# MLP input product widened over four PSUM banks with a vector-engine sum, layer loop unrolled, mask constants built later and per head

A Trainium2 kernel in raw Bass, reviewed for correctness before it was run.

## The reference

~~~python
import jax, jax.numpy as jnp
from jax import lax
import numpy as np
D_MODEL = 1024
BATCH = 1
SEQ = 256
DEPTH = 2
CHUNK = 64
Q_BLOCK = 128
RMS_EPS = 1e-6
ROPE_THETA = 10000.0
NEG_INF = -1e30
A_HEADS = 16
A_KV_HEADS = 2
A_GROUP = A_HEADS // A_KV_HEADS
A_HEAD_DIM = 64
A_WINDOW = 128
A_WIN_CHUNKS = A_WINDOW // CHUNK
B_HEADS = 8
B_Q_LORA = 384
B_KV_LORA = 256
B_NOPE = 64
B_ROPE = 32
B_V = 64
B_QK = B_NOPE + B_ROPE
D_FF = 4 * D_MODEL
IN_SPLITS = (A_HEADS * A_HEAD_DIM, A_KV_HEADS * A_HEAD_DIM, A_KV_HEADS * A_HEAD_DIM,
             B_Q_LORA, B_KV_LORA + B_ROPE, D_MODEL, D_MODEL)
IN_COLS = sum(IN_SPLITS)
IN_OFFSETS = tuple(int(v) for v in np.cumsum(IN_SPLITS)[:-1])
kernel_name = "hybrid_swa_sink_mla_gated_encoder"
def rms_norm(x, g):
    xf = x.astype(jnp.float32)
    y = xf * lax.rsqrt(jnp.mean(xf * xf, axis=-1, keepdims=True) + RMS_EPS)
    return (y * g.astype(jnp.float32)).astype(x.dtype)
def rope_angles(positions, dim):
    inv_freq = ROPE_THETA ** (-jnp.arange(0, dim, 2, dtype=jnp.float32) / dim)
    ang = positions.astype(jnp.float32)[..., None] * inv_freq
    return jnp.cos(ang), jnp.sin(ang)
def apply_rope(x, cos, sin):
    c = cos[:, :, None, :]
    s = sin[:, :, None, :]
    xf = x.astype(jnp.float32)
    x1, x2 = jnp.split(xf, 2, axis=-1)
    return jnp.concatenate([x1 * c - x2 * s, x2 * c + x1 * s], axis=-1).astype(x.dtype)
def swa_sink_attention(q, k, v, sinks):
    B, S = q.shape[:2]
    n_chunks = S // CHUNK
    qc = q.reshape(B, n_chunks, CHUNK, A_KV_HEADS, A_GROUP, A_HEAD_DIM)
    def band(t):
        tc = t.reshape(B, n_chunks, CHUNK, A_KV_HEADS, A_HEAD_DIM)
        tp = jnp.pad(tc, ((0, 0), (A_WIN_CHUNKS - 1, 0), (0, 0), (0, 0), (0, 0)))
        return jnp.concatenate([tp[:, j:j + n_chunks] for j in range(A_WIN_CHUNKS)], axis=2)
    kb = band(k)
    vb = band(v)
    key_chunk = (jnp.arange(n_chunks)[:, None] - (A_WIN_CHUNKS - 1)
                 + jnp.repeat(jnp.arange(A_WIN_CHUNKS), CHUNK)[None, :])
    valid = key_chunk >= 0
    scale = A_HEAD_DIM ** -0.5
    s = jnp.einsum('bcqkgd,bcskd->bckgqs', qc, kb).astype(jnp.float32) * scale
    s = jnp.where(valid[None, :, None, None, None, :], s, NEG_INF)
    sink = sinks.astype(jnp.float32).reshape(A_KV_HEADS, A_GROUP)[None, None, :, :, None, None]
    logits = jnp.concatenate([s, jnp.broadcast_to(sink, s.shape[:-1] + (1,))], axis=-1)
    p = jax.nn.softmax(logits, axis=-1)[..., :-1].astype(v.dtype)
    o = jnp.einsum('bckgqs,bcskd->bcqkgd', p, vb)
    return o.reshape(B, S, A_HEADS * A_HEAD_DIM)
def mla_attention(q, k, v):
    B, S = q.shape[:2]
    n_blocks = S // Q_BLOCK
    qb = q.reshape(B, n_blocks, Q_BLOCK, B_HEADS, B_QK).transpose(1, 0, 2, 3, 4)
    key_chunk = jnp.arange(S) // CHUNK
    scale = B_QK ** -0.5
    def block(args):
        qi, i = args
        s = jnp.einsum('bqhd,bkhd->bhqk', qi, k).astype(jnp.float32) * scale
        q_chunk = (i * Q_BLOCK + jnp.arange(Q_BLOCK)) // CHUNK
        mask = key_chunk[None, :] <= q_chunk[:, None]
        s = jnp.where(mask[None, None], s, NEG_INF)
        p = jax.nn.softmax(s, axis=-1).astype(v.dtype)
        return jnp.einsum('bhqk,bkhd->bqhd', p, v)
    o = lax.map(block, (qb, jnp.arange(n_blocks)))
    return o.transpose(1, 0, 2, 3, 4).reshape(B, S, B_HEADS * B_V)
def hybrid_layer(x, cos_a, sin_a, cos_b, sin_b, g_mix_pre, g_mix_post, g_mlp_pre, g_mlp_post,
                 w_in, b_gate, sinks, q_norm, kv_norm, w_uq, w_ukv, w_oa, w_ob, w_out,
                 w_mlp_in, w_mlp_out):
    B, S = x.shape[:2]
    u = rms_norm(x, g_mix_pre)
    proj = u @ w_in
    qa, ka, va, cq, ckv, ga, gb = jnp.split(proj, IN_OFFSETS, axis=-1)
    qa = apply_rope(qa.reshape(B, S, A_HEADS, A_HEAD_DIM), cos_a, sin_a)
    ka = apply_rope(ka.reshape(B, S, A_KV_HEADS, A_HEAD_DIM), cos_a, sin_a)
    va = va.reshape(B, S, A_KV_HEADS, A_HEAD_DIM)
    y_a = swa_sink_attention(qa, ka, va, sinks)
    cq = rms_norm(cq, q_norm)
    qb = (cq @ w_uq).reshape(B, S, B_HEADS, B_QK)
    q_nope, q_pe = jnp.split(qb, [B_NOPE], axis=-1)
    qb = jnp.concatenate([q_nope, apply_rope(q_pe, cos_b, sin_b)], axis=-1)
    c_kv, k_pe = jnp.split(ckv, [B_KV_LORA], axis=-1)
    c_kv = rms_norm(c_kv, kv_norm)
    kv = (c_kv @ w_ukv).reshape(B, S, B_HEADS, B_NOPE + B_V)
    k_nope, vb = jnp.split(kv, [B_NOPE], axis=-1)
    k_pe = apply_rope(k_pe[:, :, None, :], cos_b, sin_b)
    kb = jnp.concatenate([k_nope, jnp.broadcast_to(k_pe, (B, S, B_HEADS, B_ROPE))], axis=-1)
    y_b = mla_attention(qb, kb, vb)
    gate_a = jax.nn.sigmoid(ga + b_gate[0])
    gate_b = jax.nn.sigmoid(gb + b_gate[1])
    mixed = gate_a * (y_a @ w_oa) + gate_b * (y_b @ w_ob)
    x = x + rms_norm(mixed @ w_out, g_mix_post)
    h = rms_norm(x, g_mlp_pre)
    h = jnp.square(jax.nn.relu(h @ w_mlp_in)) @ w_mlp_out
    return x + rms_norm(h, g_mlp_post)
def setup_inputs(seed: int = 0) -> dict:
    key = jax.random.key(seed)
    ks = jax.random.split(key, 24)
    def w(k, shape, fan_in):
        return jax.random.normal(k, shape, jnp.float32) * fan_in ** -0.5
    def gain(k, n):
        return 1.0 + 0.05 * jax.random.normal(k, (DEPTH, n), jnp.float32)
    x = jax.random.normal(ks[0], (BATCH, SEQ, D_MODEL), jnp.float32)
    positions = jnp.broadcast_to(jnp.arange(SEQ, dtype=jnp.int32)[None, :], (BATCH, SEQ))
    return {
        "x": x,
        "positions": positions,
        "g_mix_pre": gain(ks[1], D_MODEL),
        "g_mix_post": gain(ks[2], D_MODEL),
        "g_mlp_pre": gain(ks[3], D_MODEL),
        "g_mlp_post": gain(ks[4], D_MODEL),
        "w_in": w(ks[5], (DEPTH, D_MODEL, IN_COLS), D_MODEL),
        "b_gate": 0.1 * jax.random.normal(ks[6], (DEPTH, 2, D_MODEL), jnp.float32),
        "sinks": 0.5 * jax.random.normal(ks[7], (DEPTH, A_HEADS), jnp.float32),
        "q_norm": gain(ks[8], B_Q_LORA),
        "kv_norm": gain(ks[9], B_KV_LORA),
        "w_uq": w(ks[10], (DEPTH, B_Q_LORA, B_HEADS * B_QK), B_Q_LORA),
        "w_ukv": w(ks[11], (DEPTH, B_KV_LORA, B_HEADS * (B_NOPE + B_V)), B_KV_LORA),
        "w_oa": w(ks[12], (DEPTH, A_HEADS * A_HEAD_DIM, D_MODEL), A_HEADS * A_HEAD_DIM),
        "w_ob": w(ks[13], (DEPTH, B_HEADS * B_V, D_MODEL), B_HEADS * B_V),
        "w_out": w(ks[14], (DEPTH, D_MODEL, D_MODEL), D_MODEL),
        "w_mlp_in": w(ks[15], (DEPTH, D_MODEL, D_FF), D_MODEL),
        "w_mlp_out": w(ks[16], (DEPTH, D_FF, D_MODEL), D_FF),
    }
def reference(x, positions, g_mix_pre, g_mix_post, g_mlp_pre, g_mlp_post, w_in, b_gate, sinks,
              q_norm, kv_norm, w_uq, w_ukv, w_oa, w_ob, w_out, w_mlp_in, w_mlp_out):
    cos_a, sin_a = rope_angles(positions, A_HEAD_DIM)
    cos_b, sin_b = rope_angles(positions, B_ROPE)
    for l in range(DEPTH):
        x = hybrid_layer(x, cos_a, sin_a, cos_b, sin_b,
                         g_mix_pre[l], g_mix_post[l], g_mlp_pre[l], g_mlp_post[l],
                         w_in[l], b_gate[l], sinks[l], q_norm[l], kv_norm[l],
                         w_uq[l], w_ukv[l], w_oa[l], w_ob[l], w_out[l],
                         w_mlp_in[l], w_mlp_out[l])
    return x
_drawn_inputs = setup_inputs
def setup_inputs(seed=0):
    import zlib
    import numpy as np
    out = dict(_drawn_inputs(seed))
    spreads = {}
    factors = {'sinks': 8.0}
    for name, (base, spread) in spreads.items():
        noise = np.random.default_rng([zlib.crc32(name.encode()), seed]).standard_normal(out[name].shape)
        drawn = base * np.exp(spread * noise) if base else spread * noise
        out[name] = __import__('jax').numpy.asarray(drawn.astype(out[name].dtype))
    for name, factor in factors.items():
        out[name] = (out[name] * factor).astype(out[name].dtype)
    return out
~~~

## The kernel before

This version passed the check below.

Parts that the change does not touch are left out, as marked.

~~~python
from contextlib import ExitStack
import concourse.bass as bass
import numpy as np
from concourse import mybir
F32 = mybir.dt.float32
F32R = mybir.dt.float32r
I32 = mybir.dt.int32
BF16 = mybir.dt.bfloat16
ALU = mybir.AluOpType
ACT = mybir.ActivationFunctionType
AX = mybir.AxisListType.X
P = 128
D = 1024
SEQ = 256
DEPTH = 2
CHUNK = 64
TT = SEQ // P
KD = D // P
EPS = 1e-6
THETA = 10000.0
NEG = -1e30
AH, AKV, AD = 16, 2, 64
AG = AH // AKV
BH, BQL, BKL, BN, BR, BV = 8, 384, 256, 64, 32, 64
BQK = BN + BR
DFF = 4 * D
COL = 512
KQ, KV = BQL // P, BKL // P
C_Q, C_KV, C_CQ = 0, AH * AD, AH * AD + 2 * AKV * AD
C_CKV = C_CQ + BQL
C_GATE = C_CKV + BKL + BR
SCALE_A = AD ** -0.5
SCALE_B = BQK ** -0.5
NCHUNK = SEQ // CHUNK
AK, BK = AD + P // CHUNK, BQK + NCHUNK
A_KEYS = (slice(0, P), slice(CHUNK, SEQ))
A_AT = (slice(0, P), slice(P, P + SEQ - CHUNK))
NGAIN = KD + KD + KQ + KV
G_PRE, G_MLP, G_QN, G_KVN = 0, KD, 2 * KD, 2 * KD + KQ
GAINS = ((G_PRE, KD), (G_MLP, KD), (G_QN, KQ), (G_KVN, KV))
LOADS = (
# ... lines 42 to 45 left out
NL = len(LOADS)
NP = 2 * NL
RAW = 4
RING = 4
MJ = DFF // COL
L_MLP = 32
L_LOOP = L_MLP + 6
LOOP_J = MJ - 3
assert NL == 64 and LOADS[L_MLP][0] == "mlp" and LOADS[L_MLP - 1][0] == "out"
def piece_rows(p):
    nk = LOADS[p // 2][1]
    cut = (nk + 1) // 2
    return (0, cut) if p % 2 == 0 else (cut, nk)
QUANTA = ([("A", 0, g, h, 4) for g in range(AKV) for h in (0, 4)]
          + [("A", 1, g, h, 2) for g in range(AKV) for h in (0, 2, 4, 6)]
          + [("B", 0, 0, h, 4) for h in (0, 4)] + [("B", 1, 0, h, 2) for h in (0, 2, 4, 6)])
NQ = len(QUANTA)
CONST_STEPS = 15
NSTEP = NQ + 2
P_STEP = 28
YLAST = [1, 3, 7, 11, 13, 17]
NY = len(YLAST)
EXTRA = {1: [("qA", 1, 0)], 3: [("qA", 1, 1)],
         4: [("qB", 0, 0)], 5: [("kB", 0, 0)], 6: [("qB", 0, 1), ("y", 0)], 7: [("kB", 0, 1)],
         8: [("qB", 1, 0), ("y", 1)], 9: [("qB", 1, 1)], 10: [("kB", 1, 0)], 11: [("kB", 1, 1)],
         12: [("y", 2)], 15: [("y", 3)], 18: [("y", 4)]}
def fill_order():
# ... lines 73 to 82 left out
FILLS = fill_order()
NF = len(FILLS)
FILL = {name: i for i, name in enumerate(FILLS)}
HI_KINDS = ("x", "cq", "ckv", "y", "mix", "xm", "h")
HI_FILL = {name: i for i, name in enumerate(f for f in FILLS if f[0] in HI_KINDS)}
NHI = len(HI_FILL)
assert NF % 2 == 0
PROJ = {n: i for i, n in enumerate(("kv", "q0", "q1", "uq0", "uq1", "ukv0", "ukv1"))}
POOL_ROPED = {n: i for i, n in enumerate(("kA", "kpe", "q", "qB"))}
GATED = {n: i for i, n in enumerate(("g0", "g1", "g2", "g3", "oa0", "ob0", "oa1", "ob1"))}
SUMS = {n: i for i, n in enumerate((s, t) for s in ("x", "cq", "ckv", "mixpost", "xm", "mlppost") for t in range(TT))}
NSUM = len(SUMS)
SUM_PARTS = [(n, h) for n in SUMS for h in range(2 if n[0] in ("mixpost", "mlppost") else 1)]
NPART = len(SUM_PARTS)
WIDTH = {"x": D, "cq": BQL, "ckv": BKL, "mixpost": D, "xm": D, "mlppost": D}
# ... lines 98 to 103 left out
class Steps:
    def __init__(self, eng, sem, per_layer=0, per_j=0):
        self.eng, self.sem, self.per_layer, self.per_j, self.n, self.pos = eng, sem, per_layer, per_j, 0, None
    def link(self, instruction):
        instruction.then_inc(self.sem, 1)
        self.n += 1
        self.eng.wait_ge(self.sem, self.n if self.pos is None else self.pos.count(self.per_layer, self.n, self.per_j))
def build(nc, x_d, pos_d, g_mix_pre, g_mix_post, g_mlp_pre, g_mlp_post, w_in, b_gate, sinks_d, q_norm,
          kv_norm, w_uq, w_ukv, w_oa, w_ob, w_out, w_mlp_in, w_mlp_out, out_d):
    ctx = ExitStack()
    with ctx:
        def sb(name, shape, dt=F32):
            return ctx.enter_context(nc.sbuf_tensor(name, shape, dt))
        def sem(name):
            return ctx.enter_context(nc.semaphore(name))
        raw = sb("raw", [P, RAW, 4 * COL])
        w_hi = sb("w_hi", [P, RING, 2 * COL], F32R)
        w_lo = sb("w_lo", [P, RING, 2 * COL], F32R)
        s1_hi = sb("s1_hi", [P, KD, SEQ], F32R)
        s1_lo = sb("s1_lo", [P, KD, SEQ], F32R)
        s2_hi = sb("s2_hi", [P, KD, SEQ], F32R)
        s2_lo = sb("s2_lo", [P, KD, SEQ], F32R)
        x = sb("x", [P, TT, D])
        tok = sb("tok", [P, TT, D])
        gate_a = sb("gate_a", [P, TT, D])
        gate_b = sb("gate_b", [P, TT, D])
        k_b = sb("k_b", [P, TT, BH * BQK])
        latent = sb("latent", [P, TT, BQL + BKL + BR])
        kv_a = sb("kv_a", [P, TT, 2 * AKV * AD])
# ... lines 133 to 167 left out
        acc = [ctx.enter_context(nc.psum_tensor(f"acc{i}", [P, COL], F32)) for i in range(4)]
        sc = [ctx.enter_context(nc.psum_tensor(f"sc{i}", [P, COL], F32)) for i in range(2)]
        tp = [ctx.enter_context(nc.psum_tensor(f"tp{i}", [P, COL], F32)) for i in range(2)]
# ... lines 171 to 188 left out
        sink_arg = sem("sink_arg")
        sink_exp = sem("sink_exp")
        probs_ready = sem("probs_ready")
        pv_done = sem("pv_done")
        y_out = sem("y_out")
        gated_out = sem("gated_out")
        tanh_done = sem("tanh_done")
        mixed = sem("mixed")
        relu_done = sem("relu_done")
        h_ready = sem("h_ready")
        rstd2_ready = sem("rstd2_ready")
        h_hi = sem("h_hi")
        h_split = sem("h_split")
        gains_loaded = sem("gains_loaded")
        gains_turned = sem("gains_turned")
        gains_now = sem("gains_now")
        sinks_loaded = sem("sinks_loaded")
        bias_loaded = sem("bias_loaded")
        post_loaded = sem("post_loaded")
# ... lines 208 to 218 left out
        def raw_view(p):
            n, N = p // 2, LOADS[p // 2][2]
            k0, k1 = piece_rows(p)
            return raw[:, n % RAW, k0 * N:k1 * N]
        def split_view(buf, p):
            k0, k1 = piece_rows(p)
            return buf[:, p % RING, 0:(k1 - k0) * LOADS[p // 2][2]]
        def stationary(name):
# ... lines 227 to 236 left out
                return s1_hi, s1_lo, 4, 4, yi - 4
            if kind == "mix":
                return s1_hi, s1_lo, 4 * name[1], 4, name[2]
            if kind == "h":
                return s2_hi, s2_lo, 0, 4, name[1]
        def bank(name):
            return tp[FILL[name] % 2]
        def bank_of_h(buf, b):
            return buf[:, b, 0:COL].rearrange("p (k n) -> p k n", k=2)
        def q_col(i):
            kind, t, g, h, n = QUANTA[i]
            return t * AH + g * AG + h if kind == "A" else TT * AH + t * BH + h
        def q_of_group(t, g):
            return tok[:, t, g * COL:(g + 1) * COL].rearrange("p (h d) -> p h d", h=AG)
        def y_cols(yi):
            c = 8 * yi
            return slice(c, c + 8)
        def quantum_shape(i):
            kind, t, g, h, n = QUANTA[i]
            return n, COL // n, (CHUNK if kind == "A" and t == 1 else 0)
        def first_of_y(i):
            return next(y for y in range(NY) if i <= YLAST[y])
        def rope(eng, steps, scratch, q, heads, half, t, stride, copies=None):
            n = 2 * heads * half
            tmp = scratch[:, 0:n].rearrange("p (h c d) -> p h c d", h=heads, c=2)
# ... lines 262 to 271 left out
        def _(sp):
            sp.dma_start(pos_i[:, :], pos_d[0].rearrange("(t p) -> p t", p=P),
                         allow_slow_non_contiguous=True).then_inc(pos_loaded, 16)
            sp.dma_start(x[:, 0, :], x_d[0, 0:P, :]).then_inc(x_loaded[0], 16)
            for src, (c, n) in zip((g_mix_pre, g_mlp_pre, q_norm, kv_norm), GAINS):
                sp.dma_start(gain_rows[DEPTH * c:DEPTH * (c + n), :],
                             src.rearrange("l (k p) -> (l k) p", p=P)).then_inc(gains_loaded, 16)
            def raw_free(pos, n):
                sp.wait_ge(lo_ready, pos.count(NP, 2 * n + 2, 8))
            def load(pos, n, src, wait=True):
                _, nk, N = LOADS[n]
                if wait:
                    raw_free(pos, n)
                sp.dma_start(raw[:, n % RAW, 0:nk * N].rearrange("p (k n) -> p k n", k=nk),
                             src.rearrange("(k p) n -> p k n", p=P)).then_inc(raw_full[n % RAW], 16)
            with sp.Fori(0, DEPTH) as l:
                pos = Pos(l)
                w = w_in[l]
                n = 0
                for c0, N in ((C_CQ, BQL), (C_CKV, BKL + BR), (C_KV, 2 * AKV * AD), (0, COL), (COL, COL)):
                    for h in range(2):
                        if n == 6:
                            raw_free(pos, n)
                            sp.dma_start(sink_in[:, :], sinks_d[l].partition_broadcast(P)).then_inc(sinks_loaded, 16)
                        load(pos, n, w[h * COL:(h + 1) * COL, c0:c0 + N], wait=n != 6)
                        n += 1
# ... lines 298 to 305 left out
                for c in range(4):
                    if c == 3:
                        for i, src in enumerate((g_mix_post, g_mlp_post)):
                            sp.dma_start(post_g[:, i, :], src[l].partition_broadcast(P)).then_inc(post_loaded, 16)
                    for h in range(2):
                        load(pos, n, w[h * COL:(h + 1) * COL, C_GATE + c * COL:C_GATE + (c + 1) * COL])
# ... lines 312 to 316 left out
                assert n == L_MLP
                def mlp_in(pos, n, j):
                    for h in range(2):
                        load(pos, n + h, w_mlp_in[l][h * COL:(h + 1) * COL, bass.ts(j, COL)])
# ... lines 321 to 335 left out
            for t in range(TT):
                for c in range(2):
                    sp.wait_ge(x_ready[t], 4 * DEPTH + c + 1)
                    cols = slice(c * COL, (c + 1) * COL)
                    sp.dma_start(out_d[0, t * P:(t + 1) * P, cols], x[:, t, cols]).then_inc(stored[2 * t + c], 16)
            for done in stored:
                sp.wait_ge(done, 16)
        @block.gpsimd
        def _(pool):
# ... lines 345 to 349 left out
            ins.then_inc(freq_ready, 1)
            pool.wait_ge(freq_ready, 1)
            steps.link(g.memset(ident[:, :], 0.0))
            g.affine_select(out=ident[:, :], in_=ident[:, :], compare_op=ALU.not_equal, fill=1.0,
                            base=0, pattern=[[-1, P]], channel_multiplier=1).then_inc(ident_ready, 1)
            pool.wait_ge(ident_ready, 1)
            for i, value in enumerate([EPS, -0.5, D ** -0.5]):
                ins = g.memset(norm_k[:, i], value)
            steps.link(ins)
            consts = Steps(pool, consts_ready)
            def chunk_rows(view, low, high, inside, outside):
                _, heads, n = view.shape
                consts.link(g.memset(view, inside))
                consts.link(g.affine_select(
                    out=view, in_=view, compare_op=ALU.is_ge, fill=outside, base=-CHUNK * low,
                    pattern=[[0, heads], [1, n]], channel_multiplier=-CHUNK))
                consts.link(g.affine_select(
                    out=view, in_=view, compare_op=ALU.is_ge, fill=outside, base=CHUNK * (high + 1) - 1,
                    pattern=[[0, heads], [-1, n]], channel_multiplier=CHUNK))
            chunk_rows(qT_a[AD:AK, :, :], 0, 0, 1.0, 0.0)
            chunk_rows(qT_b[BQK:BK, :, :], 0, 0, 1.0, 0.0)
            chunk_rows(kT_a[AD:AK, :, A_AT[0]], -1, 0, 0.0, NEG)
            chunk_rows(kT_a[AD:AK, :, A_AT[1]], 0, 1, 0.0, NEG)
            chunk_rows(kT_b[BQK:BK, :, :], 1 - NCHUNK, 0, 0.0, NEG)
            assert consts.n == CONST_STEPS
            pool.wait_ge(sines, 2)
            steps.link(g.tensor_tensor(cost[:, :, :], turns[:, :, :], turns[:, :, :], ALU.mult))
            steps.link(g.tensor_scalar(cost[:, :, :], cost[:, :, :], -2.0, 1.0, ALU.mult, ALU.add))
            g.tensor_scalar(sint[:, :, 0, :], sint[:, :, 1, :], -1.0, None, ALU.mult).then_inc(tables_ready, 1)
            pool.wait_ge(tables_ready, 1)
            def to_rstd(pos, name):
                c = SUMS[name]
                v = var[:, c:c + 1]
                pool.wait_ge(sums_ready, pos.count(NPART, SUM_PARTS.index((name, 0)) + 1))
                steps.link(g.tensor_tensor(v, sums[:, 0, c:c + 1], norm_k[:, 0], ALU.add))
                if (name, 1) in SUM_PARTS:
                    pool.wait_ge(sums_ready, pos.count(NPART, SUM_PARTS.index((name, 1)) + 1))
                    steps.link(g.tensor_tensor(v, v, sums[:, 1, c:c + 1], ALU.add))
                g.tensor_tensor(rstd[:, c:c + 1], v, norm_k[:, 1], ALU.pow).then_inc(rstd_ready, 1)
            def pool_rope(q, heads, half, t, stride, copies=None):
                return rope(g, steps, gate_a[:, 1, 0:COL], q, heads, half, t, stride, copies)
            def square(pos, j):
                for t in range(TT):
                    pool.wait_ge(relu_done, pos.count(TT * MJ, TT * j + t + 1, TT))
                    if j > 1:
                        pool.wait_ge(h_split, pos.count(TT * (MJ - 1), TT * (j - 2) + t + 1, TT))
                    g.tensor_tensor(tok[:, t, 0:COL], k_b[:, t, 0:COL], k_b[:, t, 0:COL], ALU.mult).then_inc(h_ready, 1)
            origin = steps.n
            with pool.Fori(0, DEPTH) as l:
                pos = Pos(l)
                steps.per_layer = 33
                steps.pos, first = pos, steps.n
                for t in range(TT):
                    to_rstd(pos, ("x", t))
                for t in range(TT):
                    to_rstd(pos, ("cq", t))
                for t in range(TT):
                    to_rstd(pos, ("ckv", t))
                for t in range(TT):
                    pool.wait_ge(proj_out, pos.count(14, 2 * PROJ["kv"] + t + 1))
                    pool_rope(kv_a[:, t, 0:AKV * AD].rearrange("p (h c d) -> p h c d", h=AKV, c=2), AKV, AD // 2, t, 1)\
                        .then_inc(pool_roped, 1)
                    pool.wait_ge(pool_roped, pos.count(8, t + 1))
                for t in range(TT):
                    pool.wait_ge(latent_out, pos.count(2 * TT, TT + t + 1))
                    kp = latent[:, t, BQL + BKL:BQL + BKL + BR]
                    pool_rope(kp.rearrange("p (h c d) -> p h c d", h=1, c=2), 1, BR // 2, t, 2,
                              copies=k_b[:, t, :].rearrange("p (h d) -> p h d", h=BH)[:, :, BN:BQK])\
                        .then_inc(pool_roped, 1)
                    pool.wait_ge(pool_roped, pos.count(8, 2 * POOL_ROPED["kpe"] + t + 1))
                for c in range(2):
                    pool.wait_ge(proj_out, pos.count(14, 2 * PROJ[f"q{c}"] + 2))
                    pool_rope(q_of_group(1, c).rearrange("p h (c d) -> p h c d", c=2), AG, AD // 2, 1, 1)\
                        .then_inc(pool_roped, 1)
                    pool.wait_ge(pool_roped, pos.count(8, 2 * POOL_ROPED["q"] + c + 1))
                for t in range(TT):
                    pool.wait_ge(proj_out, pos.count(14, 2 * PROJ["uq1"] + t + 1))
                    qb = gate_b[:, t, 0:BH * BQK].rearrange("p (h d) -> p h d", h=BH)[:, :, BN:BQK]
                    pool_rope(qb.rearrange("p h (c d) -> p h c d", c=2), BH, BR // 2, t, 2).then_inc(pool_roped, 1)
                    pool.wait_ge(pool_roped, pos.count(8, 2 * POOL_ROPED["qB"] + t + 1))
                for c in range(2):
                    cols = slice(c * COL, (c + 1) * COL)
                    for t in range(TT):
                        pool.wait_ge(gated_out, pos.count(16, 2 * GATED[f"ob{c}"] + t + 1))
                        g.tensor_tensor(tok[:, t, cols], gate_a[:, t, cols], gate_b[:, t, cols], ALU.add)\
                            .then_inc(mixed, 1)
# ... lines 436 to 438 left out
                c = SUMS[("xm", 0)]
                pool.wait_ge(rstd_ready, pos.count(NSUM, c + 2))
                steps.link(g.tensor_tensor(rstd2[:, :], rstd[:, c:c + TT], rstd[:, c:c + TT], ALU.mult))
                g.tensor_tensor(rstd2_mean[:, :], rstd2[:, :], norm_k[:, 2].to_broadcast([P, TT]), ALU.mult)\
# ... lines 443 to 452 left out
        def _(act):
# ... lines 454 to 497 left out
            def sum_x(pos, name, at):
                act.wait_ge(x_loaded[name[1]], 16)
                act.wait_ge(x_ready[name[1]], pos.count(4, at))
                sum_squares(name, 0, x[:, name[1], :]).then_inc(sums_ready, 1)
            def rs(name):
                c = SUMS[name]
                return rstd[:, c:c + 1]
            def wait_rstd(pos, name):
                act.wait_ge(rstd_ready, pos.count(NSUM, SUMS[name] + 1))
            def used(pos, p, per_j=8):
                act.wait_ge(piece_used, pos.count(NP, RING + p + 1, per_j))
            def post_sums(pos, name, p, between=None):
                t = name[1]
                for c in range(2):
                    if t == 0:
                        act.wait_ge(tile0_done, pos.count(4, (0 if name[0] == "mixpost" else 2) + c + 1))
                    else:
                        used(pos, p - 2 + 2 * c)
                    sum_squares(name, c, acc[2 * c + t][:, :]).then_inc(sums_ready, 1)
                    if c == 0 and between is not None:
                        between()
            def relu(pos, j, p, banks):
                used(pos, p)
                for t in range(TT):
                    if j > 0:
                        act.wait_ge(h_ready, pos.count(TT * MJ, TT * (j - 1) + t + 1, TT))
                    s.activation(k_b[:, t, 0:COL], banks[t][:, :], ACT.Relu).then_inc(relu_done, 1)
            def h_hi_of(pos, j, k0, p):
                if p is not None:
                    used(pos, p)
                for b in range(2):
                    act.wait_ge(h_ready, pos.count(TT * MJ, TT * j + b + 1, TT))
                    s.copy(s2_hi[:, k0 + 2 * b:k0 + 2 * b + 2, :], bank_of_h(tok, b)).then_inc(h_hi, 1)
            def exps(pos, i):
                kind, t, g, h, n = QUANTA[i]
                n, w, skip = quantum_shape(i)
                c = q_col(i)
                act.wait_ge(neg_max, pos.count(NQ, i + 1))
                if i >= 2:
                    act.wait_ge(tp_full, pos.count(NF, FILL[("P", i - 2)] + 1))
                for a in range(n):
                    ins = s.activation(probs[:, i % 2, a * w + skip:(a + 1) * w], sc[i % 2][:, a * w + skip:(a + 1) * w],
                                       ACT.Exp, bias=neg_m[:, c + a:c + a + 1], scale=SCALE_A if kind == "A" else SCALE_B,
                                       accum_out=row_sum[:, c + a:c + a + 1])
                ins.then_inc(probs_ready, 1)
            state = [0]
            with act.Fori(0, DEPTH) as l:
                pos = Pos(l)
                state[0] = 0
                act.wait_ge(gains_now, pos.count(1, 1))
                turned_hi(pos, ("x", 0, 0))
                hi(pos, 0)
                turned_hi(pos, ("x", 0, 1))
                hi(pos, 3)
                turned_hi(pos, ("x", 1, 0))
                turned_hi(pos, ("x", 1, 1))
# ... lines 554 to 556 left out
                for t in range(TT):
                    act.wait_ge(latent_out, pos.count(2 * TT, t + 1))
                    sum_squares(("cq", t), 0, latent[:, t, 0:BQL]).then_inc(sums_ready, 1)
                hi(pos, 10)
                for t in range(TT):
                    act.wait_ge(latent_out, pos.count(2 * TT, TT + t + 1))
                    sum_squares(("ckv", t), 0, latent[:, t, BQL:BQL + BKL]).then_inc(sums_ready, 1)
                hi(pos, 14)
                used(pos, 11)
                for t in range(TT):
                    if t == 0:
                        s.activation(v_tail[:, :], acc[0][CHUNK:P, AKV * AD:2 * AKV * AD], ACT.Copy,
                                     scale=rstd[CHUNK:P, SUMS[("x", 0)]:SUMS[("x", 0)] + 1])
                    s.activation(kv_a[:, t, :], acc[t][:, 0:2 * AKV * AD], ACT.Copy, scale=rs(("x", t))).then_inc(proj_out, 1)
                turned_hi(pos, ("cq", 0))
                turned_hi(pos, ("cq", 1))
# ... lines 573 to 597 left out
                for i in range(NSTEP):
# ... lines 599 to 609 left out
                    if i < NQ:
                        exps(pos, i)
                        if i in YLAST[:4]:
                            yi = YLAST.index(i)
                            act.wait_ge(sink_arg, pos.count(4, yi + 1))
                            s.activation(sink_e[:, y_cols(yi)], sink_e[:, y_cols(yi)], ACT.Exp).then_inc(sink_exp, 1)
                p = P_STEP + NSTEP
# ... lines 617 to 643 left out
                relu(pos, 1, 71, sc)
                hi(pos, 79)
                base = 2 * L_LOOP
                assert base == 76
                with act.Fori(0, LOOP_J) as j:
                    here = Pos(l, j)
                    hi(here, base + 4)
                    h_hi_of(here, 1, 0, base - 1)
                    hi(here, base + 6)
                    relu(here, 2, base + 3, sc)
                    hi(here, base + 11)
                base += 8 * LOOP_J
                state[0] = base + 4
                hi(pos, base + 4)
                h_hi_of(pos, MJ - 2, 0, base - 1)
                hi(pos, base + 6)
                relu(pos, MJ - 1, base + 3, sc)
                hi(pos, base + 8)
                h_hi_of(pos, MJ - 1, 4, None)
                hi(pos, NP - 1)
                act.wait_ge(rstd2_ready, pos.count(1, 1))
                post_sums(pos, ("mlppost", 0), NP - 1)
                post_sums(pos, ("mlppost", 1), NP - 1)
        @block.vector
        def _(dve):
            v = nc.vector
# ... lines 670 to 699 left out
            def lo(pos, upto):
                while state[0] <= upto:
                    p = state[0]
                    dve.wait_ge(hi_ready, pos.count(NP, p + 1, 8))
                    v.tensor_tensor(split_view(w_lo, p), raw_view(p), split_view(w_hi, p).bitcast(F32), ALU.subtract)\
                        .then_inc(lo_ready, 1)
                    state[0] += 1
            def turned_lo(pos, name):
# ... lines 708 to 732 left out
                                                     scalar=gain[:, col + k:col + k + 1], in1=hiv[:, k, :],
                                                     op0=ALU.mult, op1=ALU.subtract)
                    ins.then_inc(tp_done, 1)
            def h_lo_of(pos, j, k0):
                for b in range(2):
                    dve.wait_ge(h_hi, pos.count(TT * (MJ - 1), TT * (j - 1) + b + 1, TT))
                    kk = slice(k0 + 2 * b, k0 + 2 * b + 2)
                    v.tensor_tensor(s2_lo[:, kk, :], bank_of_h(tok, b), s2_hi[:, kk, :].bitcast(F32), ALU.subtract)\
                        .then_inc(h_split, 1)
            def turned_copy(pos, name):
                dve.wait_ge(tp_full, pos.count(NF, FILL[name] + 1))
                b = bank(name)
                if name[0] == "kA":
                    for g in range(AKV):
                        for t in range(TT):
                            ins = v.tensor_copy(kT_a[0:AD, g, A_AT[t]], b[g * AD:(g + 1) * AD, A_KEYS[t]])
                elif name[0] == "qA":
                    _, t, g = name
                    for odd in range(2):
# ... lines 752 to 770 left out
            def used(pos, p):
                dve.wait_ge(piece_used, pos.count(NP, RING + p + 1))
            def rs(name):
                c = SUMS[name]
# ... lines 775 to 796 left out
            def normalise(pos, yi):
# ... lines 798 to 809 left out
                v.tensor_tensor(dst.rearrange("p (h d) -> p h d", h=8),
                                acc[2 + yi % 2][:, :].rearrange("p (h d) -> p h d", h=8),
                                denom[:, c].unsqueeze(2).to_broadcast([P, 8, 64]), ALU.mult).then_inc(y_out, 1)
            def gate_logits(pos, c):
                used(pos, P_STEP + 4 * c + 3)
# ... lines 815 to 818 left out
                for t in range(TT):
                    v.scalar_tensor_tensor(out=gt[:, t, (c % 2) * COL:(c % 2 + 1) * COL], in0=acc[t][:, :],
                                           scalar=rs(("x", t)), in1=bias_g[:, c * COL:(c + 1) * COL],
                                           op0=ALU.mult, op1=ALU.add).then_inc(gated_out, 1)
            def gated(pos, p, gt, c, banks):
                used(pos, p)
# ... lines 825 to 828 left out
            def update_x(pos, name, which, between=None):
# ... lines 830 to 839 left out
                if between is not None:
                    between()
                wait_rstd(pos, name)
                for c in range(2):
                    cols = slice(c * COL, (c + 1) * COL)
                    v.scalar_tensor_tensor(out=x[:, t, cols], in0=probs[:, c, :], scalar=rs(name), in1=x[:, t, cols],
                                           op0=ALU.mult, op1=ALU.add).then_inc(x_ready[t], 1)
                dve.wait_ge(x_ready[t], pos.count(4, 4 + 2 * which))
            state = [0]
            with dve.Fori(0, DEPTH) as l:
                pos = Pos(l)
                state[0] = 0
                steps.pos, first = pos, steps.n
                steps.per_layer = 36
                dve.wait_ge(gains_now, pos.count(1, 1))
                lo(pos, 1)
                turned(pos, ("x", 0, 0))
                turned(pos, ("x", 0, 1))
                lo(pos, 3)
                turned(pos, ("x", 1, 0))
                turned(pos, ("x", 1, 1))
                for n0, (c0, N, pair, p) in enumerate(((0, BQL, 0, 3), (BQL, BKL + BR, 1, 7))):
# ... lines 862 to 927 left out
                lo(pos, 72)
                for t in range(TT):
                    turned(pos, ("h", t))
                lo(pos, 79)
                base = 2 * L_LOOP
                with dve.Fori(0, LOOP_J) as j:
                    here = Pos(l, j)
                    lo(here, base + 4)
                    h_lo_of(here, 1, 0)
                    lo(here, base + 11)
                base += 8 * LOOP_J
                state[0] = base + 4
                lo(pos, base + 4)
                h_lo_of(pos, MJ - 2, 0)
                lo(pos, base + 8)
                h_lo_of(pos, MJ - 1, 4)
                lo(pos, NP - 1)
                dve.wait_ge(rstd2_ready, pos.count(1, 1))
                update_x(pos, ("mlppost", 0), 1)
                update_x(pos, ("mlppost", 1), 1)
                assert steps.n - first == steps.per_layer, steps.n - first
        @block.tensor
        def _(pe):
            mm = nc.tensor.matmul
# ... lines 952 to 954 left out
            n = DEPTH * NGAIN
            nc.tensor.transpose(sc[0][:, 0:n], gain_rows[:, :], ident[0:n, 0:n]).then_inc(gains_turned, 1)
            def turn(pos, name, blocks):
                b = bank(name)
# ... lines 959 to 965 left out
            def product(pos, p, k0, stat, banks, start=False, stop=False, tiles=(0, 1), release=True, mark=None,
                        free=None):
                a, b = piece_rows(p)
                N = LOADS[p // 2][2]
                h, low = stat
                pe.wait_ge(lo_ready, pos.count(NP, 2 * RAW + p + 1, 8))
                wh = split_view(w_hi, p).rearrange("p (k n) -> p k n", k=b - a)
                wl = split_view(w_lo, p).rearrange("p (k n) -> p k n", k=b - a)
# ... lines 974 to 993 left out
            def first_product(pos, p0, kind, turned0=False):
                N = LOADS[p0 // 2][2]
# ... lines 996 to 1081 left out
                    pe.wait_ge(y_out, pos.count(NY, yi + 1))
                    src = tok[:, yi // 2, (yi % 2) * COL:(yi % 2 + 1) * COL] if yi < 4 else latent[:, yi - 4, 0:COL]
                    blocks = [src[:, k * P:(k + 1) * P] for k in range(4)]
                turn(pos, name, blocks)
            def projected(pos, name):
                return lambda t: pe.wait_ge(proj_out, pos.count(14, 2 * PROJ[name] + t + 1))
            def gate_free(pos, name):
                return lambda t: pe.wait_ge(gated_out, pos.count(16, 2 * GATED[name] + t + 1))
            pair = [acc[0:2], acc[2:4]]
            with pe.Fori(0, DEPTH) as l:
                pos = Pos(l)
                first_product(pos, 0, "x")
                for i, p in enumerate(range(4, 8)):
                    product(pos, p, 4 * (i // 2), s1, pair[1], i == 0, i == 3)
                def latent_free(n):
                    return lambda t: pe.wait_ge(latent_out, pos.count(2 * TT, n * TT + t + 1))
                for i, p in enumerate(range(8, 12)):
                    product(pos, p, 4 * (i // 2), s1, pair[0], i == 0, i == 3, free=latent_free(0) if i == 0 else None)
                for t in range(TT):
# ... lines 1101 to 1118 left out
                turned(pos, ("qA", 0, 1))
                pe.wait_ge(consts_ready, CONST_STEPS)
                for i in range(NSTEP):
                    if i < NQ:
# ... lines 1123 to 1169 left out
                finish(pos, 60, 4, s1, lambda: turn_x(pos, "xm", 0))
                def mlp_in(pos, p, between=None):
                    for i in range(4):
                        if i == 2 and between is not None:
                            between()
                        pe.wait_ge(lo_ready, pos.count(NP, 2 * RAW + p + i + 1, 8))
                        wh, wl = (split_view(w, p + i).rearrange("p (k n) -> p k n", k=2) for w in (w_hi, w_lo))
                        for f in range(4):
                            out, cols = sc[f // 2][:, (f % 2) * SEQ:(f % 2 + 1) * SEQ], slice(f * P, (f + 1) * P)
                            for k in range(2):
                                kk = 2 * i + k
                                mm(out, wh[:, k, cols], s1_hi[:, kk, :], start=(i == 0 and k == 0 and f % 2 == 0), stop=False)
                                mm(out, wh[:, k, cols], s1_lo[:, kk, :], start=False, stop=False)
                                ins = mm(out, wl[:, k, cols], s1_hi[:, kk, :], start=False, stop=(i == 3 and k == 1 and f % 2 == 1))
                        ins.then_inc(piece_used, 1)
                def h_is_split(pos, j):
                    pe.wait_ge(h_split, pos.count(TT * (MJ - 1), TT * j, TT))
                def mlp_out(pos, p, start=False):
                    for i in range(4):
                        product(pos, p + i, 0, s2, pair[i // 2], start and i % 2 == 0)
                first_product(pos, 2 * L_MLP, "xm", turned0=True)
                mlp_in(pos, 68, lambda: turn_h0(pos))
                turned(pos, ("h", 1))
                mlp_out(pos, 72, start=True)
                with pe.Fori(0, LOOP_J) as j:
                    here = Pos(l, j)
                    pe.wait_ge(relu_done, here.count(TT * MJ, 2 * TT, TT))
                    mlp_in(here, 76)
                    h_is_split(here, 1)
                    mlp_out(here, 80)
                base = 2 * L_LOOP + 8 * LOOP_J
                pe.wait_ge(relu_done, pos.count(TT * MJ, TT * (MJ - 1)))
                mlp_in(pos, base)
                h_is_split(pos, MJ - 2)
                for i in range(4):
                    product(pos, base + 4 + i, 0, s2, pair[i // 2])
                h_is_split(pos, MJ - 1)
                finish(pos, base + 8, 4, s2)
_INS = ["x", "positions", "g_mix_pre", "g_mix_post", "g_mlp_pre", "g_mlp_post", "w_in", "b_gate", "sinks",
        "q_norm", "kv_norm", "w_uq", "w_ukv", "w_oa", "w_ob", "w_out", "w_mlp_in", "w_mlp_out"]
def kernel(**inputs):
    import concourse.bacc as bacc
# ... lines 1212 to 1214 left out
    for name in _INS:
        a = np.ascontiguousarray(inputs[name])
        arrays["in_" + name] = a
        args.append(nc.dram_tensor("in_" + name, a.shape, mybir.dt.from_np(a.dtype), kind="ExternalInput").ap())
    out = nc.dram_tensor("out_x", (1, SEQ, D), F32, kind="ExternalOutput").ap()
# ... lines 1220 to 1223 left out
~~~

## The change

The change joins the high and low halves of the stationary activations in one tensor, so that one 512-column matmul multiplies a weight piece by both. The middle MLP blocks therefore issue two matmuls per weight tile instead of three, using the two score banks and the two transpose banks. The vector engine then adds the two halves of each bank into `k_b`, and ScalarE applies relu in place. The layer loop becomes a Python loop with static indices, and GpSimd builds each mask for one head, copies it to the rest, and does so after the first norm statistics.

~~~diff
--- before.py
+++ after.py
@@ -59,9 +59,9 @@
 QUANTA = ([("A", 0, g, h, 4) for g in range(AKV) for h in (0, 4)]
           + [("A", 1, g, h, 2) for g in range(AKV) for h in (0, 2, 4, 6)]
           + [("B", 0, 0, h, 4) for h in (0, 4)] + [("B", 1, 0, h, 2) for h in (0, 2, 4, 6)])
 NQ = len(QUANTA)
-CONST_STEPS = 15
+CONST_STEPS = 20
 NSTEP = NQ + 2
 P_STEP = 28
 YLAST = [1, 3, 7, 11, 13, 17]
 NY = len(YLAST)
@@ -118,10 +118,10 @@
             return ctx.enter_context(nc.semaphore(name))
         raw = sb("raw", [P, RAW, 4 * COL])
         w_hi = sb("w_hi", [P, RING, 2 * COL], F32R)
         w_lo = sb("w_lo", [P, RING, 2 * COL], F32R)
-        s1_hi = sb("s1_hi", [P, KD, SEQ], F32R)
-        s1_lo = sb("s1_lo", [P, KD, SEQ], F32R)
+        s1_both = sb("s1_both", [P, 2, KD, SEQ], F32R)
+        s1_hi, s1_lo = s1_both[:, 0], s1_both[:, 1]
         s2_hi = sb("s2_hi", [P, KD, SEQ], F32R)
         s2_lo = sb("s2_lo", [P, KD, SEQ], F32R)
         x = sb("x", [P, TT, D])
         tok = sb("tok", [P, TT, D])
@@ -194,8 +194,9 @@
         gated_out = sem("gated_out")
         tanh_done = sem("tanh_done")
         mixed = sem("mixed")
         relu_done = sem("relu_done")
+        h_summed = sem("h_summed")
         h_ready = sem("h_ready")
         rstd2_ready = sem("rstd2_ready")
         h_hi = sem("h_hi")
         h_split = sem("h_split")
@@ -242,8 +243,9 @@
         def bank(name):
             return tp[FILL[name] % 2]
         def bank_of_h(buf, b):
             return buf[:, b, 0:COL].rearrange("p (k n) -> p k n", k=2)
+        h_banks = sc + tp
         def q_col(i):
             kind, t, g, h, n = QUANTA[i]
             return t * AH + g * AG + h if kind == "A" else TT * AH + t * BH + h
         def q_of_group(t, g):
@@ -283,9 +285,9 @@
                 if wait:
                     raw_free(pos, n)
                 sp.dma_start(raw[:, n % RAW, 0:nk * N].rearrange("p (k n) -> p k n", k=nk),
                              src.rearrange("(k p) n -> p k n", p=P)).then_inc(raw_full[n % RAW], 16)
-            with sp.Fori(0, DEPTH) as l:
+            for l in range(DEPTH):
                 pos = Pos(l)
                 w = w_in[l]
                 n = 0
                 for c0, N in ((C_CQ, BQL), (C_CKV, BKL + BR), (C_KV, 2 * AKV * AD), (0, COL), (COL, COL)):
@@ -355,24 +357,8 @@
             pool.wait_ge(ident_ready, 1)
             for i, value in enumerate([EPS, -0.5, D ** -0.5]):
                 ins = g.memset(norm_k[:, i], value)
             steps.link(ins)
-            consts = Steps(pool, consts_ready)
-            def chunk_rows(view, low, high, inside, outside):
-                _, heads, n = view.shape
-                consts.link(g.memset(view, inside))
-                consts.link(g.affine_select(
-                    out=view, in_=view, compare_op=ALU.is_ge, fill=outside, base=-CHUNK * low,
-                    pattern=[[0, heads], [1, n]], channel_multiplier=-CHUNK))
-                consts.link(g.affine_select(
-                    out=view, in_=view, compare_op=ALU.is_ge, fill=outside, base=CHUNK * (high + 1) - 1,
-                    pattern=[[0, heads], [-1, n]], channel_multiplier=CHUNK))
-            chunk_rows(qT_a[AD:AK, :, :], 0, 0, 1.0, 0.0)
-            chunk_rows(qT_b[BQK:BK, :, :], 0, 0, 1.0, 0.0)
-            chunk_rows(kT_a[AD:AK, :, A_AT[0]], -1, 0, 0.0, NEG)
-            chunk_rows(kT_a[AD:AK, :, A_AT[1]], 0, 1, 0.0, NEG)
-            chunk_rows(kT_b[BQK:BK, :, :], 1 - NCHUNK, 0, 0.0, NEG)
-            assert consts.n == CONST_STEPS
             pool.wait_ge(sines, 2)
             steps.link(g.tensor_tensor(cost[:, :, :], turns[:, :, :], turns[:, :, :], ALU.mult))
             steps.link(g.tensor_scalar(cost[:, :, :], cost[:, :, :], -2.0, 1.0, ALU.mult, ALU.add))
             g.tensor_scalar(sint[:, :, 0, :], sint[:, :, 1, :], -1.0, None, ALU.mult).then_inc(tables_ready, 1)
@@ -393,15 +379,32 @@
                     pool.wait_ge(relu_done, pos.count(TT * MJ, TT * j + t + 1, TT))
                     if j > 1:
                         pool.wait_ge(h_split, pos.count(TT * (MJ - 1), TT * (j - 2) + t + 1, TT))
                     g.tensor_tensor(tok[:, t, 0:COL], k_b[:, t, 0:COL], k_b[:, t, 0:COL], ALU.mult).then_inc(h_ready, 1)
+            consts = Steps(pool, consts_ready)
+            def chunk_rows(view, low, high, inside, outside):
+                rows, heads, n = view.shape
+                head = view[:, 0, :]
+                consts.link(g.memset(head, inside))
+                consts.link(g.affine_select(out=head, in_=head, compare_op=ALU.is_ge, fill=outside,
+                                            base=-CHUNK * low, pattern=[[1, n]], channel_multiplier=-CHUNK))
+                consts.link(g.affine_select(out=head, in_=head, compare_op=ALU.is_ge, fill=outside,
+                                            base=CHUNK * (high + 1) - 1, pattern=[[-1, n]], channel_multiplier=CHUNK))
+                consts.link(g.tensor_copy(view[:, 1:, :], head.unsqueeze(1).to_broadcast([rows, heads - 1, n])))
             origin = steps.n
-            with pool.Fori(0, DEPTH) as l:
+            for l in range(DEPTH):
                 pos = Pos(l)
                 steps.per_layer = 33
-                steps.pos, first = pos, steps.n
+                steps.pos, steps.n, first = pos, origin, origin
                 for t in range(TT):
                     to_rstd(pos, ("x", t))
+                if l == 0:
+                    chunk_rows(qT_a[AD:AK, :, :], 0, 0, 1.0, 0.0)
+                    chunk_rows(kT_a[AD:AK, :, A_AT[0]], -1, 0, 0.0, NEG)
+                    chunk_rows(kT_a[AD:AK, :, A_AT[1]], 0, 1, 0.0, NEG)
+                    chunk_rows(qT_b[BQK:BK, :, :], 0, 0, 1.0, 0.0)
+                    chunk_rows(kT_b[BQK:BK, :, :], 1 - NCHUNK, 0, 0.0, NEG)
+                    assert consts.n == CONST_STEPS
                 for t in range(TT):
                     to_rstd(pos, ("cq", t))
                 for t in range(TT):
                     to_rstd(pos, ("ckv", t))
@@ -521,8 +524,12 @@
                 for t in range(TT):
                     if j > 0:
                         act.wait_ge(h_ready, pos.count(TT * MJ, TT * (j - 1) + t + 1, TT))
                     s.activation(k_b[:, t, 0:COL], banks[t][:, :], ACT.Relu).then_inc(relu_done, 1)
+            def relu_of_sum(pos, j):
+                for b in range(2):
+                    act.wait_ge(h_summed, pos.count(TT * (MJ - 2), TT * (j - 2) + b + 1, TT))
+                    s.activation(k_b[:, b, 0:COL], k_b[:, b, 0:COL], ACT.Relu).then_inc(relu_done, 1)
             def h_hi_of(pos, j, k0, p):
                 if p is not None:
                     used(pos, p)
                 for b in range(2):
@@ -540,9 +547,9 @@
                                        ACT.Exp, bias=neg_m[:, c + a:c + a + 1], scale=SCALE_A if kind == "A" else SCALE_B,
                                        accum_out=row_sum[:, c + a:c + a + 1])
                 ins.then_inc(probs_ready, 1)
             state = [0]
-            with act.Fori(0, DEPTH) as l:
+            for l in range(DEPTH):
                 pos = Pos(l)
                 state[0] = 0
                 act.wait_ge(gains_now, pos.count(1, 1))
                 turned_hi(pos, ("x", 0, 0))
@@ -649,16 +656,16 @@
                     here = Pos(l, j)
                     hi(here, base + 4)
                     h_hi_of(here, 1, 0, base - 1)
                     hi(here, base + 6)
-                    relu(here, 2, base + 3, sc)
+                    relu_of_sum(here, 2)
                     hi(here, base + 11)
                 base += 8 * LOOP_J
                 state[0] = base + 4
                 hi(pos, base + 4)
                 h_hi_of(pos, MJ - 2, 0, base - 1)
                 hi(pos, base + 6)
-                relu(pos, MJ - 1, base + 3, sc)
+                relu_of_sum(pos, MJ - 1)
                 hi(pos, base + 8)
                 h_hi_of(pos, MJ - 1, 4, None)
                 hi(pos, NP - 1)
                 act.wait_ge(rstd2_ready, pos.count(1, 1))
@@ -738,8 +745,17 @@
                     dve.wait_ge(h_hi, pos.count(TT * (MJ - 1), TT * (j - 1) + b + 1, TT))
                     kk = slice(k0 + 2 * b, k0 + 2 * b + 2)
                     v.tensor_tensor(s2_lo[:, kk, :], bank_of_h(tok, b), s2_hi[:, kk, :].bitcast(F32), ALU.subtract)\
                         .then_inc(h_split, 1)
+            def sum_h(pos, j, p):
+                dve.wait_ge(piece_used, pos.count(NP, RING + p + 1, 8))
+                for b in range(2):
+                    dve.wait_ge(h_ready, pos.count(TT * MJ, TT * (j - 1) + b + 1, TT))
+                    for f in range(2):
+                        bank = h_banks[2 * b + f]
+                        ins = v.tensor_reduce(k_b[:, b, f * SEQ:(f + 1) * SEQ],
+                                              bank[:, :].rearrange("p (a n) -> p n a", a=2), AX, ALU.add)
+                    ins.then_inc(h_summed, 1)
             def turned_copy(pos, name):
                 dve.wait_ge(tp_full, pos.count(NF, FILL[name] + 1))
                 b = bank(name)
                 if name[0] == "kA":
@@ -845,12 +861,13 @@
                     v.scalar_tensor_tensor(out=x[:, t, cols], in0=probs[:, c, :], scalar=rs(name), in1=x[:, t, cols],
                                            op0=ALU.mult, op1=ALU.add).then_inc(x_ready[t], 1)
                 dve.wait_ge(x_ready[t], pos.count(4, 4 + 2 * which))
             state = [0]
-            with dve.Fori(0, DEPTH) as l:
+            origin = steps.n
+            for l in range(DEPTH):
                 pos = Pos(l)
                 state[0] = 0
-                steps.pos, first = pos, steps.n
+                steps.pos, steps.n, first = pos, origin, origin
                 steps.per_layer = 36
                 dve.wait_ge(gains_now, pos.count(1, 1))
                 lo(pos, 1)
                 turned(pos, ("x", 0, 0))
@@ -933,13 +950,17 @@
                 with dve.Fori(0, LOOP_J) as j:
                     here = Pos(l, j)
                     lo(here, base + 4)
                     h_lo_of(here, 1, 0)
+                    lo(here, base + 6)
+                    sum_h(here, 2, base + 3)
                     lo(here, base + 11)
                 base += 8 * LOOP_J
                 state[0] = base + 4
                 lo(pos, base + 4)
                 h_lo_of(pos, MJ - 2, 0)
+                lo(pos, base + 6)
+                sum_h(pos, MJ - 1, base + 3)
                 lo(pos, base + 8)
                 h_lo_of(pos, MJ - 1, 4)
                 lo(pos, NP - 1)
                 dve.wait_ge(rstd2_ready, pos.count(1, 1))
@@ -1087,9 +1108,9 @@
                 return lambda t: pe.wait_ge(proj_out, pos.count(14, 2 * PROJ[name] + t + 1))
             def gate_free(pos, name):
                 return lambda t: pe.wait_ge(gated_out, pos.count(16, 2 * GATED[name] + t + 1))
             pair = [acc[0:2], acc[2:4]]
-            with pe.Fori(0, DEPTH) as l:
+            for l in range(DEPTH):
                 pos = Pos(l)
                 first_product(pos, 0, "x")
                 for i, p in enumerate(range(4, 8)):
                     product(pos, p, 4 * (i // 2), s1, pair[1], i == 0, i == 3)
@@ -1181,8 +1202,21 @@
                                 mm(out, wh[:, k, cols], s1_hi[:, kk, :], start=(i == 0 and k == 0 and f % 2 == 0), stop=False)
                                 mm(out, wh[:, k, cols], s1_lo[:, kk, :], start=False, stop=False)
                                 ins = mm(out, wl[:, k, cols], s1_hi[:, kk, :], start=False, stop=(i == 3 and k == 1 and f % 2 == 1))
                         ins.then_inc(piece_used, 1)
+                def mlp_in_wide(pos, p):
+                    for i in range(4):
+                        pe.wait_ge(lo_ready, pos.count(NP, 2 * RAW + p + i + 1, 8))
+                        wh, wl = (split_view(w, p + i).rearrange("p (k n) -> p k n", k=2) for w in (w_hi, w_lo))
+                        for f in range(4):
+                            bank, cols = h_banks[f], slice(f * P, (f + 1) * P)
+                            for k in range(2):
+                                kk = 2 * i + k
+                                mm(bank[:, :].rearrange("p (a n) -> p a n", a=2), wh[:, k, cols], s1_both[:, :, kk, :],
+                                   start=(i == 0 and k == 0), stop=False)
+                                ins = mm(bank[:, SEQ:2 * SEQ], wl[:, k, cols], s1_hi[:, kk, :], start=False,
+                                         stop=(i == 3 and k == 1))
+                        ins.then_inc(piece_used, 1)
                 def h_is_split(pos, j):
                     pe.wait_ge(h_split, pos.count(TT * (MJ - 1), TT * j, TT))
                 def mlp_out(pos, p, start=False):
                     for i in range(4):
@@ -1193,14 +1227,14 @@
                 mlp_out(pos, 72, start=True)
                 with pe.Fori(0, LOOP_J) as j:
                     here = Pos(l, j)
                     pe.wait_ge(relu_done, here.count(TT * MJ, 2 * TT, TT))
-                    mlp_in(here, 76)
+                    mlp_in_wide(here, 76)
                     h_is_split(here, 1)
                     mlp_out(here, 80)
                 base = 2 * L_LOOP + 8 * LOOP_J
                 pe.wait_ge(relu_done, pos.count(TT * MJ, TT * (MJ - 1)))
-                mlp_in(pos, base)
+                mlp_in_wide(pos, base)
                 h_is_split(pos, MJ - 2)
                 for i in range(4):
                     product(pos, base + 4 + i, 0, s2, pair[i // 2])
                 h_is_split(pos, MJ - 1)
~~~

## The check

The check is the build for the chip, then a run in the instruction-level simulator with its race detector on. The run must end, and the outputs must be finite and agree with the reference within bounds. The ways it can end:

A. it passes
B. a data race: two accesses to the same memory (SBUF, PSUM or DRAM) that nothing orders, a PSUM bank conflict among them
C. a semaphore race: a wait that different increments can meet, or an increment or clear that is not ordered with a wait and can change what the wait sees
D. deadlock or hang: instructions wait on each other for ever, whether the build finds the cycle, the simulator stops, or the run times out
E. NaN or inf turns up in an output or on the way
F. wrong values: finite, but they differ from the reference by more than the check allows
G. a read of memory that was never written or still holds another tile's data, or an access out of bounds
H. the build refuses the kernel: no space, an operand or instruction that the hardware rules do not allow, or a check of the builder such as low-precision accumulation
I. the chip stops the program with an error

## The review, before the run

**Banks of `mlp_in_wide`.** `h_banks = sc + tp` gives PE four banks, and `sum_h` on DVE reads all four.
- First trip: the last users of `tp` are the `("h", t)` turns. `turned(pos, ("h", 1))` stands before `mlp_out(pos, 72, start=True)`, so both turns are consumed. The `sc` banks are covered by `relu_done >= 2 * TT`.
- Later trips: trip j waits for `2*TT + TT*j`, which is relu of block j+1. That relu waits on `h_summed`, hence on the DVE reads.
- Next layer: before `finish`, PE waits `h_is_split(pos, MJ - 1)`. That split needs block 7's square, relu and sum, so new transposes into `tp` cannot overtake DVE.

`mlp_out` writes only `acc`, so no bank is shared while DVE reads.

**Accumulation.** The first matmul in each bank has `start=True` and covers all 512 columns. The Trainium skill's PSUM page says this clears the written bits of the whole bank. The `wl` matmul then adds to columns 256–511. The halves are `wh*hi` and `wh*lo + wl*hi`, and their sum is the old three-term result. `stop` lands on only half of the bank, as it did in the old `mlp_in`.

**`k_b`.** The writer changes from ACT to DVE, followed by ACT in place.
- `sum_h(j)` waits `h_ready` at `TT*(j-1)+b+1`, so Pool has squared the previous block in that slot.
- The increment sits on the second reduce of each pair, and DVE runs in order.
- Bank `2b+f` goes to columns `f*SEQ`, matching the old `sc[f//2]` placement and `bank_of_h`.

**Counts.** `MJ` is 8 and `LOOP_J` is 5. `h_summed` gets 2×(5+1) = 12 per layer, which is `TT * (MJ - 2)`. `relu_of_sum` waits from 1 (block 2, b=0) to 12 (block 7, b=1). `relu_done` stays at 16 per layer. In the loop, `sum_h` waits for piece 79 with stride 8; after it, for 119.

**Deadlock.** In a trip, DVE does lo 80, the split, lo 81–82, the sum, then lo 83–87. The sum needs PE through piece 79, whose lo is already made. Pieces 81–82 need only ring slots freed by 77–78. ACT takes pieces 80–82 before its relu, so neither engine waits for something behind the other. PE needs piece 83 only after the sum is possible. The tail at 116–124 has the same shape.

**Unrolled layers.** Waits still use `l*per_layer`, so Pool and DVE must restart their local count. Both do, with `steps.n, first = pos, origin, origin`. Layer 1 then waits 33 or 36 beyond layer 0. Static `w_in[l]` and similar indices are simpler than register ones.

**Mask constants.** Five calls of four links make 20, equal to `CONST_STEPS`. The removed heads dimension had step 0 in the pattern, so copying head 0 gives the same values. For `kT_a` the copy covers one head, which is legal. Each step waits on the previous one. PE waits `consts_ready` before scores. The norm statistics that Pool now waits on first do not depend on the masks.

**Shapes and space.** The moving operand `s1_both[:, :, kk, :]` is [128, 2, 256], or 512 columns, within the limit on the Trainium skill's TensorE page. The output view has the same shape and fills one bank. `tensor_reduce` reduces an innermost dimension of 2 to fp32, and its PSUM input is legal. SBUF size is unchanged and one semaphore is added.

**Least trust.** The builder surface: `s1_hi` and `s1_lo` are now views rather than tensors, the positional arguments of `tensor_reduce` are unconfirmed, and `Pos.count` now mixes a Python int with a loop expression inside the inner loops. The shown code already slices views and already defines `AX`, so each looks ordinary. Among the ordering arguments, the reuse of `tp` across the layer edge is the finest and is closed by `h_is_split`.

Chances: A 86%, B 4%, C 1%, D 2%, E 1%, F 2%, G 1%, H 3%, I 0%.

Forecast: A

## The result

The version failed with a data race.

~~~text
RaceCondition: Serialization hazard (Pool instruction with Q7 core 4 writing SBUF partitions 64-79 then Pool instruction with Q7 core 0 writing SBUF partitions 64-79): the earlier instruction is Pool instruction #49 and engine Pool is only synchronized with Pool instructions through #48 when the current instruction issues; two Q7 cores both reading, or both writing, the same 16 SBUF partitions at the same time can corrupt data and hang the Pool engine (seen on trn2 hardware). Make the Pool engine wait for the earlier instruction's completion before it issues the current one.
Earlier instruction:
I-411 :  PL TensorTensor wait:S[pool_step]>=6 out=[dt.float32@rstd_set+1:[[12, 128], [1, 1]]] in=[dt.float32@var_set+1:[[12, 128], [1, 1]], dt.float32@norm_k_set+1:[[3, 128], [1, 1]]] op=AluOpType.pow  update:S[rstd_ready]++1
Current instruction:
I-412 :  PL Memset out=[dt.float32@qT_a_set+131072:[[2048, 2], [1, 128]]] mode=Const constant=1065353216  update:S[consts_ready]++1
~~~

## The repair

A later version passed the same check. Against the failing version:

~~~diff
--- before.py
+++ after.py
@@ -392,18 +392,19 @@
                 consts.link(g.tensor_copy(view[:, 1:, :], head.unsqueeze(1).to_broadcast([rows, heads - 1, n])))
             origin = steps.n
             for l in range(DEPTH):
                 pos = Pos(l)
                 steps.per_layer = 33
                 steps.pos, steps.n, first = pos, origin, origin
                 for t in range(TT):
                     to_rstd(pos, ("x", t))
                 if l == 0:
+                    pool.wait_ge(rstd_ready, TT)
                     chunk_rows(qT_a[AD:AK, :, :], 0, 0, 1.0, 0.0)
                     chunk_rows(kT_a[AD:AK, :, A_AT[0]], -1, 0, 0.0, NEG)
                     chunk_rows(kT_a[AD:AK, :, A_AT[1]], 0, 1, 0.0, NEG)
                     chunk_rows(qT_b[BQK:BK, :, :], 0, 0, 1.0, 0.0)
                     chunk_rows(kT_b[BQK:BK, :, :], 1 - NCHUNK, 0, 0.0, NEG)
                     assert consts.n == CONST_STEPS
                 for t in range(TT):
                     to_rstd(pos, ("cq", t))
                 for t in range(TT):
~~~

## Why

**The pair.** The message names two Pool instructions in a row.

The earlier one, I-411, is the last instruction of `to_rstd`: `g.tensor_tensor(rstd[:, c:c + 1], v, norm_k[:, 1], ALU.pow).then_inc(rstd_ready, 1)`. Its output is `rstd_set+1`, column 1, which is `SUMS[("x", 1)]`. Its `pool_step>=6` fits the visible links: the `ident` memset, `norm_k`, two for `cost`, then one add each for ("x", 0) and ("x", 1). This assumes the elided start of the Pool block holds no link.

The current one, I-412, is the first instruction of the first mask: `consts.link(g.memset(head, inside))` with `head` taken from `qT_a[AD:AK, :, :]`. The access pattern agrees: 131072 is 64 × 2048, so it starts at partition 64 and covers 2 partitions by 128 elements.

**The missing order.** The `pow` has an increment, but Pool does not wait for `rstd_ready` before going on. The adds before it go through `steps.link` and are waited for. That is why the tool says Pool is synchronised through #48 and the `pow` is #49. I-412 shows no wait.

**Why program order is not enough.** The `pow` covers 128 partitions from partition 0, so core 4 writes partitions 64–79. The memset starts at partition 64, and the tool assigns its write there to core 0. This fits cores counted from an instruction's first partition, which is an inference from the message. Two cores may then write one 16-partition group at the same time. The bytes differ (`rstd` and `qT_a`); the hazard is by partition group.

**What brought it in.** Before the change, the masks followed `steps.link(ins)`, which waits, and every mask instruction was linked. Moving the `chunk_rows` calls behind `to_rstd(pos, ("x", t))` put an unwaited instruction in front of them. The `pow` was harmless where its successor also covered 128 partitions from partition 0: each core then meets only its own earlier work.

**The repair.** It adds one line, `pool.wait_ge(rstd_ready, TT)`, before the first `chunk_rows`. In the code shown only `to_rstd` increments `rstd_ready`, and two calls have run by then. The value 2 is therefore reached only when both `pow` instructions have completed. Pool issues the memset after that.

This is a cure, since it adds the real ordering on completion. Inside `chunk_rows` every instruction is linked, including the last, so the later jumps between start partitions and the return to `("cq", t)` are already covered. No further wait was needed for the check.

**Unrelated lines.** The repair leaves alone `mlp_in_wide`, `sum_h`, `relu_of_sum`, the `s1_both` views, the unrolled layer loop and the per-head copy. The repaired version passed with them in place. Moving the masks back before the statistics should also remove this pair (not run).

The report does not settle what bytes, if any, this pair would spoil.

## On a chip

It can: the tool message says that two cores writing the same 16 partitions at once can corrupt data and hang the Pool engine, "seen on trn2 hardware". The Trainium skill's GPSIMD Engine Reference supports part of the mechanism, since it says consecutive Pool instructions are no barrier between the cores. Its measured case is a stale read, and it gives core k the fixed partitions 16k to 16k+15, so core 0 writing partitions 64-79 rests on the tool message alone. This pair itself was not run on a chip.

## The review in hindsight

The miss is in the mask paragraph: "Each step waits on the previous one. PE waits `consts_ready` before scores. The norm statistics that Pool now waits on first do not depend on the masks."

The first sentence holds for links inside `chunk_rows`. It was not checked for the first memset against whatever now stands before it. The last sentence is true but looked only for a data dependency; whether Pool's program order suffices was not asked.

Three lines would have shown the unwaited pair before a run. `to_rstd` ends in `.then_inc(rstd_ready, 1)` with no wait by Pool. The next Pool instruction after the move writes `qT_a[AD:AK, ...]`, which starts at partition 64, while the `pow` starts at 0. In the old file the same memset followed `steps.link(ins)`.

The surrounding style was a hint too: each `pool_rope` is followed at once by `pool.wait_ge(pool_roped, ...)`.

The list of ordering questions covered the four PSUM banks, `k_b` and the counts, but had no entry for Pool against itself. B received 4%. The "least trust" paragraph pointed at the builder surface and the reuse of `tp`, neither of which failed.

## What to carry to other kernels

When Pool instructions are moved, look at the instruction that now stands directly before the moved block and ask whether Pool waits for its completion. An increment meant for another engine is not such a wait.

Compare start partitions as well as bytes: in the failure above, a 128-partition write followed by a write starting at partition 64 put, by the tool's account, two cores on one 16-partition group although the tensors were different. There, a wait by Pool on the earlier instruction's own semaphore, at the count its completion brings, cured it.
